# A change to a kernel

A Trainium2 kernel in raw Bass. Each change is traced through the code before it is run; then its result is given, and at the end why.

## The inputs

From the reference program:

~~~python
D_MODEL = 1024
BATCH = 1
SEQ = 256
DEPTH = 2
GRID_W = 64
CTX_LEN = 256
EPS = 1e-6
N_MOD = 6
CONV_W = 4
RG_HEADS = 6
RG_HEAD_DIM = 128
RG_WIDTH = RG_HEADS * RG_HEAD_DIM
RG_C = 8.0
FN_GROUPS = 4
FN_GROUP_DIM = 64
FN_WIDTH = FN_GROUPS * FN_GROUP_DIM
EVEN_IN = 2 * RG_WIDTH + FN_WIDTH
EVEN_MIX = RG_WIDTH + FN_WIDTH
ML_HEADS = 4
ML_HEAD_DIM = 128
ML_WIDTH = ML_HEADS * ML_HEAD_DIM
ML_CHUNK = 128
ML_N_GATES = 2 * 2 * ML_HEADS
ML_COLS = 4 * ML_WIDTH + ML_N_GATES
MLA_HEADS = 8
MLA_NOPE = 64
MLA_ROPE = 32
MLA_V = 64
MLA_Q_LORA = 384
MLA_KV_LORA = 256
MLA_WIDTH = MLA_HEADS * MLA_V
MLA_COLS = MLA_Q_LORA + MLA_KV_LORA + MLA_ROPE
ODD_IN = ML_COLS + MLA_COLS
ODD_MIX = ML_WIDTH + MLA_WIDTH
ATTN_BLOCK = 128
ROPE_THETA = 10000.0
PEER_HEADS = 8
PEER_KEY_DIM = 256
PEER_N_KEYS = 128
PEER_N_EXPERTS = PEER_N_KEYS * PEER_N_KEYS
PEER_TOPK = 16
PEER_BLOCK = 128
N_EVEN = (DEPTH + 1) // 2
N_ODD = DEPTH // 2
kernel_name = "hybrid_rglru_fnet_mlstm_mla_peer_dit"
~~~

The reference program's inputs, by name, type and shape:

~~~text
x: float32 [1, 256, 1024]
c: float32 [1, 1024]
ctx: float32 [1, 256, 1024]
c_ctx: float32 [1024]
mod_w: float32 [2, 1024, 6144]
mod_b: float32 [2, 6144]
norm_mix_g: float32 [2, 1024]
norm_ffn_g: float32 [2, 1024]
ev_w_in: float32 [1, 1024, 1792]
ev_w_out: float32 [1, 1024, 1024]
rg_conv_w: float32 [1, 4, 768]
rg_conv_b: float32 [1, 768]
rg_wa: float32 [1, 2, 6, 128, 128]
rg_ba: float32 [1, 2, 768]
rg_wx: float32 [1, 2, 6, 128, 128]
rg_bx: float32 [1, 2, 768]
rg_lam: float32 [1, 2, 768]
fn_w: float32 [1, 4, 64, 64]
fn_b: float32 [1, 256]
od_w_in: float32 [1, 1024, 2736]
od_w_out: float32 [1, 1024, 1024]
ml_conv_w: float32 [1, 4, 1024]
ml_conv_b: float32 [1, 1024]
ml_gate_b: float32 [1, 16]
ml_head_g: float32 [1, 512]
mla_q_norm_g: float32 [1, 384]
mla_w_uq: float32 [1, 384, 768]
mla_kv_norm_g: float32 [1, 256]
mla_w_ukv: float32 [1, 256, 1024]
peer_w_q: float32 [2, 1024, 2048]
peer_keys: float32 [2, 2, 8, 128, 128]
peer_u: float32 [2, 16384, 1024]
peer_v: float32 [2, 16384, 1024]
final_g: float32 [1024]
~~~

## The kernel

This version passes the check below. Parts that the changes do not touch are left out, as marked.

~~~python
import math
from contextlib import ExitStack
import concourse.bass as bass
import numpy as np
from concourse import mybir
ALU = mybir.AluOpType
ACT = mybir.ActivationFunctionType
F32 = mybir.dt.float32
I32 = mybir.dt.int32
U32 = mybir.dt.uint32
AX = mybir.AxisListType.X
P = 128
D = 1024
KT = D // P
SEG = 256
T = 2 * SEG
EPS = 1e-6
N_MOD = 6
CONV_W = 4
RG_H = 6
EV_J = 14
ML_H = 4
MLA_H = 8
NOPE, ROPE, VD = 64, 32, 64
QD = NOPE + ROPE
Q_LORA, KV_LORA = 384, 256
PH = 8
NK = 128
TOPK = 16
# ... lines 30 to 36 stand in the diff
GATE_ROWS = 100
HALF_ROWS = 36
GELU_C = 0.044715
GELU_S = math.sqrt(2.0 / math.pi)
def offsets(spec):
    out, at = {}, 0
    for name, *shape in spec:
        out[name] = (at, shape)
        at += math.prod(shape)
    return out, at
COLS, N_COLS = offsets([
    ("cond", KT, 2), ("mod_b", 2, N_MOD * KT), ("norm_g", 2, 2, KT), ("final_g", KT),
    ("rg_conv_w", RG_H, CONV_W), ("rg_conv_b", RG_H), ("rg_ba", 2, RG_H), ("rg_bx", 2, RG_H),
    ("rg_lam", 2, RG_H), ("fn_b", 2), ("ml_conv_w", 8, CONV_W), ("ml_conv_b", 8),
    ("ml_gate_b", 1), ("ml_head_g", ML_H), ("q_norm_g", Q_LORA // P), ("kv_norm_g", KV_LORA // P)])
CONSTS, N_CONSTS = offsets([
    ("ident", P), ("chan_dft", 2, P), ("time_dft", 2, 2, SEG), ("rope_cos", SEG),
    ("rope_sin", SEG), ("rope_swap", QD), ("causal", 2, 2, SEG), ("pick", 2 * ML_H, P),
    ("iota", TOPK)])
EVEN, N_EVEN = offsets([("rg_w", 2, 2, RG_H, P), ("fn_w", 2, 64)])
# ... lines 57 to 59 left out
    at, shape = table[name]
# ... lines 61 to 66 left out
class Steps:
    def __init__(self, engine, semaphore):
        self.engine, self.semaphore, self.n, self.base = engine, semaphore, 0, 0
    def __call__(self, instruction):
        self.n += 1
        instruction.then_inc(self.semaphore, 1)
        self.engine.wait_ge(self.semaphore, self.base + self.n)
class Norm:
    def __init__(self, name, sem, src, squares, bank, work, out, tokens, blocks, eps_of=None):
        self.src, self.squares, self.bank, self.work, self.out = src, squares, bank, work, out
        self.tokens, self.blocks = tokens, blocks
        self.squared = sem(f"{name}_squared")
        self.summed = sem(f"{name}_summed")
        self.mean = sem(f"{name}_mean")
        self.root = sem(f"{name}_root")
        self.scaled = sem(f"{name}_scaled")
        self.ready = sem(f"{name}_ready")
    def act_squares(self, act):
        for d in range(self.blocks):
            if d >= 2:
                act.wait_ge(self.summed, d - 1)
            act.activation(self.squares[:, d % 2, 0:self.tokens], self.src(d),
                           ACT.Square).then_inc(self.squared, 1)
    def pe_sums(self, pe, ones):
        for d in range(self.blocks):
            pe.wait_ge(self.squared, d + 1)
            pe.matmul(self.bank, ones, self.squares[:, d % 2, 0:self.tokens], start=(d == 0),
                      stop=(d == self.blocks - 1)).then_inc(self.summed, 1)
    def dve_mean(self, dve):
        dve.wait_ge(self.summed, self.blocks)
        dve.tensor_scalar(self.work, self.bank, 1.0 / (self.blocks * P), EPS, ALU.mult,
                          ALU.add).then_inc(self.mean, 1)
    def act_root(self, act):
        act.wait_ge(self.mean, 1)
        act.activation(self.work, self.work, ACT.Sqrt).then_inc(self.root, 1)
    def dve_scale(self, dve, steps):
        dve.wait_ge(self.root, 1)
        steps(dve.reciprocal(self.work, self.work))
        for d in range(self.blocks):
            dve.tensor_tensor(self.out(d), self.src(d), self.work, ALU.mult).then_inc(self.scaled, 1)
    def act_affine(self, act, parts, scale, shift):
        for d in range(self.blocks):
            act.wait_ge(self.scaled, d + 1)
            for n, part in enumerate(parts):
                at = self.out(d)[:, part]
                if shift is None:
                    last = act.activation(at, at, ACT.Copy, scale=scale(d, n))
                else:
                    last = act.activation(at, at, ACT.Identity, scale=scale(d, n), bias=shift(d, n))
            last.then_inc(self.ready, 1)
# ... lines 117 to 123 left out
        steps(dve.scalar_tensor_tensor(out=p, in0=p, scalar=1.0 / k, in1=z2, op0=ALU.add, op1=ALU.mult))
    steps(dve.scalar_tensor_tensor(out=p, in0=p, scalar=1.0, in1=z, op0=ALU.add, op1=ALU.mult))
    steps(dve.tensor_scalar(p, p, 2.0, None, ALU.mult))
def backbone(nc, hT0, cols_in, consts_in, mod_w, ev_in, ev_out, even_in, od, w_uq,
             w_uk, w_uv, od_out, peer_q, peer_keys, peer_u, peer_v, out):
    with ExitStack() as ctx:
# ... lines 130 to 132 left out
        def sem(name):
            phase_sems.append(nc.alloc_semaphore(name=name))
            return phase_sems[-1]
        def end_phase():
            nc.clear_and_free_semaphores(phase_sems)
            nc.all_engine_barrier()
            phase_sems.clear()
        ps = ctx.enter_context(nc.psum_tensor("banks", [P, 8, 512], F32))
        hT = sb("hT", [P, KT, T])
        uT = sb("uT", [P, KT, T])
        cols = sb("cols", [P, N_COLS])
        consts = sb("consts", [P, N_CONSTS])
        ones = sb("ones", [P, P])
        modc = sb("modc", [P, 2, N_MOD, KT, 2])
        gain = sb("gain", [P, 2, 2, KT, 2])
        squares = sb("squares", [P, 2, T])
        rms = sb("rms", [P, T])
        def col(name):
            return field(cols, COLS, name)
        def const(name):
            return field(consts, CONSTS, name)
# ... lines 154 to 335 stand in the diff
                                         op1=ALU.max).then_inc(lam_abs, 1)
                for n, b in enumerate(("rg_ba", "rg_bx")):
                    steps(dve.tensor_scalar(half_b[:, n], col(b).rearrange("p d h -> p (d h)"), 0.5,
                                            None, ALU.mult))
# ... lines 340 to 355 stand in the diff
                    for i in range(1, CONV_W):
                        last = dve.scalar_tensor_tensor(out=at, in0=xpad[:, h, :, i:i + SEG],
                                                        scalar=w[:, h, i:i + 1], in1=at, op0=ALU.mult,
                                                        op1=ALU.add)
# ... lines 360 to 398 stand in the diff
                        last = dve.scalar_tensor_tensor(
                            out=hT[:, n, segs[s]], in0=ps[:, BANK[n % 4], segs[s]],
                            scalar=modc[:, 0, 2, n, s:s + 1], in1=hT[:, n, segs[s]], op0=ALU.mult,
                            op1=ALU.add)
# ... lines 403 to 461 stand in the diff
                        pe.wait_ge(even_added, n - 3)
                    for k in range(KT):
                        last = pe.matmul(ps[:, BANK[n % 4], :], w_out[:, k, n * P:(n + 1) * P], mixT[:, k],
                                         start=(k == 0), stop=(k == KT - 1))
                    last.then_inc(even_out, 1)
        even_stack.close()
        end_phase()
        def peer(layer, first_token, tiles):
            name = f"peer{layer}"
            stack = ExitStack()
            def psb(what, shape, dt=F32):
                return stack.enter_context(nc.sbuf_tensor(f"{name}_{what}", shape, dt))
            def psem(what):
                return sem(f"{name}_{what}")
            segments = segs if first_token == 0 else [slice(0, SEG)]
            seg_of = 0 if first_token == 0 else 1
            n_tokens = tiles * P
# ... lines 479 to 510 left out
            dve_steps = psem("dve_steps")
# ... lines 512 to 529 left out
            norm = Norm(f"{name}_norm", sem, lambda d: hT[:, d, first_token:first_token + n_tokens],
# ... lines 531 to 534 left out
            with nc.Block() as block:
                @block.sync
                def _(sp_eng):
                    for c in range(4):
                        sp_eng.dma_start(w_q[:, c], peer_q[layer, c]).then_inc(w_q_loaded[c], 16)
                        if c == 0:
                            sp_eng.dma_start(keys[:], peer_keys[layer]).then_inc(keys_loaded, 16)
                @block.gpsimd
                def _(pool):
# ... lines 544 to 575 left out
                def _(act):
# ... lines 577 to 581 left out
                    def stage(t):
                        act.activation(xs[:], uT[:, :, tokens_of(t)], ACT.Copy).then_inc(staged, 1)
                    def take_q(n):
                        act.wait_ge(q_product, n + 1)
                        act.activation(q_sb[:].rearrange("p a b -> p (a b)"), q_ps, ACT.Copy).then_inc(q_taken, 1)
                    def take_scores(n, h):
                        act.wait_ge(scores_used, n + 1)
                        act.wait_ge(s_product, n + 1)
                        act.activation(scores[:, h].rearrange("p a b -> p (a b)"), s_ps, ACT.Copy).then_inc(s_taken, 1)
# ... lines 591 to 594 left out
                    def tile(t, more):
                        for j in range(PH):
# ... lines 597 to 601 left out
                            act.activation(gelu_t[:, 1], gelu_t[:, 0], ACT.Tanh, scale=GELU_S).then_inc(gelu_out, 1)
                            for k in range(TOPK):
# ... lines 604 to 613 left out
                                act.activation(diag[:, k], ident, ACT.Copy,
                                               scale=weight[:, j, k:k + 1]).then_inc(diag_ready, 1)
# ... lines 616 to 621 left out
                    act.wait_ge(norm.ready, KT)
# ... lines 623 to 632 left out
                def _(dve):
# ... lines 634 to 638 left out
                    def choice(chain, k, n, h, behind=True):
                        halves = [(scores[:, h, i], vals[:, i], ids[:, i]) for i in range(2)]
# ... lines 641 to 693 left out
                        else:
                            chain(dve.tensor_reduce(picked[:], hot[:], AX, ALU.add))
                            dve.scalar_tensor_tensor(out=expert[:, h], in0=picked[:, 0], scalar=float(NK),
                                                     in1=picked[:, 1], op0=ALU.mult,
                                                     op1=ALU.add).then_inc(expert_ready, 1)
                    def weigh(t, j):
                        dve.wait_ge(gelu_out, t * PH + (j + 1))
                        dve.scalar_tensor_tensor(out=weight[:, j], in0=gelu_t[:, 1], scalar=1.0, in1=xg[:],
                                                 op0=ALU.add, op1=ALU.mult).then_inc(weight_ready, 1)
# ... lines 703 to 755 left out
                def _(pe):
# ... lines 757 to 832 left out
        N_LAT = SEG
        width = dict(ODD_PARTS)
        part_at, at = {}, 0
# ... lines 836 to 846 left out
        at = 0
        PADDED = SEG + CONV_W - 1
        q_pad, at = view(work, at, ML_H, PADDED)
        k_pad, at = view(work, at, ML_H, 2, PADDED)
        after_pads = at
        v_tok, at = view(work, at, T // P, ML_H * P)
        o_tanh, at = view(work, at, ML_H, N_LAT)
        cq, at = view(work, at, Q_LORA // P, N_LAT)
        ckv, at = view(work, at, KV_LORA // P, T)
        k_rot, at = view(work, at, T)
        v_att, at = view(work, at, T // P, MLA_H * VD)
        g_in, g_forget = squares[:, 0], squares[:, 1]
        probs, at = view(work, 0, 2, T)
        h_sum, at = view(work, at, ML_H, N_LAT)
        cq_rms, at = view(work, at, N_LAT)
        den_abs, at = view(work, at, N_LAT)
        assert at <= after_pads
        base = part_at["v"]
        qs_ml, at = view(od_w, base, ML_H, N_LAT)
        ks_ml, at = view(od_w, at, ML_H, T)
        th, at = view(od_w, at, 2, T)
        chain_b, at = view(od_w, at, 8, T)
        assert at <= part_at["cq"]
        weights_ml, at = view(od_w, part_at["cq"], 2, T // P, N_LAT)
        k_att, at = view(od_w, at, 2, T)
        q_att, at = view(od_w, at, 2, N_LAT)
        q_raw, at = view(od_w, at, 2, N_LAT)
        q_sin, at = view(od_w, at, 2, N_LAT)
        c_col, at = view(od_w, at, T // P, HALF_ROWS)
        soft_a, at = view(od_w, at, 2, 4)
        h_rec, at = view(od_w, at, N_LAT)
# ... lines 878 to 880 left out
        mix2, at = view(uT_flat, 0, KT, N_LAT)
        probs_t, at = view(uT_flat, at, 2, T // P, N_LAT)
        part_loaded = {part: sem(f"od_{part}_loaded") for part, _ in ODD_PARTS}
        mla_loaded = sem("mla_weights_loaded")
        w_out2_loaded = sem("od_out_loaded")
        mix1 = Norm("mix1", sem, lambda d: hT[:, d, :], squares, ps[:, 0, :], rms[:],
                    lambda d: uT[:, d, :], T, KT)
        kv_norm = Norm("kv_norm", sem, lambda d: ckv[:, d], squares, ps[:, 0, :], rms[:],
                       lambda d: ckv[:, d], T, KV_LORA // P)
        q_norm = Norm("q_norm", sem, lambda d: cq[:, d], squares, ps[:, 7, 0:N_LAT], cq_rms,
# ... lines 891 to 918 left out
        dve_steps, act_steps = sem("odd_dve_steps"), sem("odd_act_steps")
# ... lines 920 to 923 left out
        with nc.Block() as block:
            @block.sync
            def _(sp_eng):
                for part in ("gates", "k", "q", "ckv", "krope", "cq", "v", "o"):
                    at = part_at[part]
                    sp_eng.dma_start(od_w[:, at:at + KT * width[part]],
                                     od[:, at:at + KT * width[part]]).then_inc(part_loaded[part], 16)
                sp_eng.dma_start(uv_w[:], w_uv.rearrange("p k h e -> p k (h e)")).then_inc(mla_loaded, 16)
                sp_eng.dma_start(uk_w[:], w_uk).then_inc(mla_loaded, 16)
                sp_eng.dma_start(uq_w[:], w_uq).then_inc(mla_loaded, 16)
                sp_eng.wait_ge(unit_out, unit_done["q", ML_H - 1])
                sp_eng.dma_start(w_out2, od_out).then_inc(w_out2_loaded, 16)
            @block.gpsimd
            def _(pool):
                for h in range(MLA_H):
                    if h == 0:
                        pool.wait_ge(key_ready, 1)
                    if h >= 2:
                        pool.wait_ge(att_scores, 2 * (h - 1))
                    pool.tensor_copy(k_att[NOPE:QD, h % 2], k_rot[NOPE:QD]).then_inc(k_rope_ready, 1)
            @block.scalar
            def _(act):
# ... lines 946 to 952 left out
                for n, (part, i) in enumerate(UNITS):
                    act.wait_ge(unit_out, n + 1)
                    bank = ps[:, BANK[n % 4], :]
                    if part == "gates":
                        act.activation(g_in[0:HALF_ROWS], bank[0:HALF_ROWS], ACT.Identity,
                                       bias=gate_b[0:HALF_ROWS])
                        last = act.activation(g_forget[0:HALF_ROWS], bank[64:GATE_ROWS], ACT.Identity,
                                              bias=gate_b[64:GATE_ROWS])
# ... lines 961 to 979 left out
                for n in range(2 * ML_H):
# ... lines 981 to 983 left out
                    size = T if n < ML_H else N_LAT
# ... lines 985 to 1029 left out
                for h in range(MLA_H):
                    for qt in range(2):
# ... lines 1032 to 1035 left out
                        act.activation(probs[:, qt], ps[:, 3 + qt, :], ACT.Exp, scale=ATT_SCALE,
                                       bias=soft_a[:, qt, 1:2], accum_out=soft_a[:, qt, 2:3]).then_inc(att_exp, 1)
# ... lines 1038 to 1051 left out
            def _(dve):
# ... lines 1053 to 1067 left out
                for n in range(2 * ML_H):
# ... lines 1069 to 1071 left out
                    if n < ML_H:
                        to = ks_ml[:, i].rearrange("p (s t) -> p s t", s=2)
                        src = lambda a: k4[:, i, :, a:a + SEG]
                    else:
                        to = qs_ml[:, i]
# ... lines 1077 to 1094 left out
                for s, first in ((0, 0.0), (1, B[back, 0:1])):
                    steps(dve.tensor_tensor_scan(
                        out=B[back, segs[s]][:, ::-1], data0=chain_b[back, 0, segs[s]][:, ::-1],
                        data1=chain_b[back, 3, segs[s]][:, ::-1], initial=first, op0=ALU.mult, op1=ALU.add))
# ... lines 1099 to 1102 left out
                M, C = chain_b[:, 6], chain_b[:, 5]
# ... lines 1104 to 1364 left out
        last_norm = Norm("last", sem, lambda d: hT[:, d, LAT], squares, ps[:, 0, 0:N_LAT],
                         rms[:, 0:N_LAT], lambda d: uT[:, d, LAT], N_LAT, KT)
        stored = sem("stored")
        dve_steps = sem("last_dve_steps")
        with nc.Block() as block:
            @block.scalar
            def _(act):
                last_norm.act_squares(act)
                last_norm.act_root(act)
                last_norm.act_affine(act, [slice(0, N_LAT)], lambda d, _: col("final_g")[:, d:d + 1], None)
            @block.vector
            def _(dve):
                steps = Steps(dve, dve_steps)
                last_norm.dve_mean(dve)
                last_norm.dve_scale(dve, steps)
            @block.tensor
            def _(pe):
                last_norm.pe_sums(pe, ones[:])
            @block.sync
            def _(sp_eng):
                for half in range(2):
                    blocks = slice(4 * half, 4 * half + 4)
                    sp_eng.wait_ge(last_norm.ready, 4 * half + 4)
                    sp_eng.dma_start(out[:, blocks], uT[:, blocks, LAT]).then_inc(stored, 16)
                sp_eng.wait_ge(stored, 32)
# ... lines 1390 to 1396 left out
        at, shape = CONSTS[name]
# ... lines 1398 to 1406 left out
    half = ROPE // 2
# ... lines 1408 to 1436 left out
        at, shape = COLS[name]
# ... lines 1438 to 1457 left out
        for kind in range(2):
# ... lines 1459 to 1462 left out
    at, _ = EVEN["fn_w"]
# ... lines 1464 to 1466 left out
    parts, at = {}, 0
# ... lines 1468 to 1470 left out
    gates = w[:, at:at + 16].reshape(D, 2, 2, ML_H)
# ... lines 1472 to 1479 left out
    for kind in range(2):
# ... lines 1481 to 1523 left out
~~~

## The check

Each version is built for the chip and then run in the instruction-level simulator with its race detector on. The run must end, and the outputs must be finite and agree with the reference within bounds. A version can fail by a data race, a semaphore race, a deadlock, NaN or inf, wrong values, a read of memory that it has not written, or a refusal by the build. The simulator fills memory that was never written with NaN and refuses most reads of bytes that still belong to an earlier tile.

## Change 1, to the kernel above

~~~diff
--- before.py
+++ after.py
@@ -30,7 +30,7 @@
 SLOTS = PH * TOPK
 PIECE_J = 4
 PIECES = 2 * N_MOD * KT // PIECE_J
-MOD_RING = 3
+MOD_RING = 2
 U_RING, V_RING = 8, 4
 LAG = 20
 NEG = -3.0e38
@@ -154,182 +154,168 @@
         ident = const("ident")
         loaded = sem("tables_loaded")
         ones_set = sem("ones_set")
-        mod_steps = sem("mod_steps")
         dve_steps = sem("even_dve_steps")
         act_steps = sem("even_act_steps")
         even_stack = ExitStack()
         def esb(name, shape):
             return even_stack.enter_context(nc.sbuf_tensor(name, shape, F32))
         w_in = esb("ev_w_in", [P, 7, KT, 2 * P])
-        w_out = esb("ev_w_out", [P, KT, D])
         even_w = esb("even_w", [P, N_EVEN])
         silu = esb("silu", [P, KT, 2])
-        early = esb("early", [P, MOD_RING * KT * PIECE_J * P])
+        mod_ring = esb("mod_ring", [P, MOD_RING, KT, PIECE_J * P])
+        mod_rows = esb("mod_rows", [2, 2, PIECE_J * P])
+        mixer = esb("even_mixer", [P, 10908])
         def view(base, at, *shape):
             n = math.prod(shape)
             names = "abcd"[:len(shape)]
             return base[:, at:at + n].rearrange(
                 f"p ({' '.join(names)}) -> p {' '.join(names)}",
                 **{x: s for x, s in zip(names, shape)}), at + n
-        mod_ring, _ = view(early, 0, MOD_RING, KT, PIECE_J * P)
         at = 0
-        xpad, at = view(early, at, RG_H, 2, SEG + CONV_W - 1)
-        h_fwd, _ = view(early, 0, RG_H, T)
-        xc, at = view(early, at, RG_H, T)
-        gate, at = view(early, at, RG_H, T)
-        xf, at = view(early, at, 2, T)
-        dft_w, at = view(early, at, 2, 2, P)
-        sp, at = view(early, at, 8, 2 * RG_H)
-        half_b, at = view(early, at, 2, 2 * RG_H)
+        xpad, at = view(mixer, at, RG_H, 2, SEG + CONV_W - 1)
+        decay_fwd, _ = view(mixer, 0, RG_H, T)
+        xc, at = view(mixer, at, RG_H, T)
+        gate, at = view(mixer, at, RG_H, T)
+        w_out, _ = view(mixer, 0, KT, D)
+        xf, at = view(mixer, at, 2, T)
+        dft_w, at = view(mixer, at, 2, 2, P)
+        sp, at = view(mixer, at, 8, 2 * RG_H)
+        half_b, at = view(mixer, at, 2, 2 * RG_H)
+        assert at <= 10908 and KT * D <= RG_H * (2 * (SEG + CONV_W - 1) + 2 * T)
         w_in_flat = w_in[:, :, :, :].rearrange("p a b c -> p (a b c)")
         at = 0
-        decay_t, at = view(w_in_flat, at, RG_H, T)
-        drive, at = view(w_in_flat, at, RG_H, T)
-        root_t, at = view(w_in_flat, at, RG_H, T)
-        decay, at = view(w_in_flat, at, RG_H, T)
+        root, at = view(w_in_flat, at, RG_H, T)
+        h_fwd, at = view(w_in_flat, at, RG_H, T)
+        assert at <= (RG_H // 2) * KT * 2 * P
+        h_back, at = view(w_in_flat, at, RG_H, T)
+        decay_back, at = view(w_in_flat, at, RG_H, T)
         xw, at = view(w_in_flat, at, 4, 2, 2 * P)
         mixT = uT
+        segs = [slice(0, SEG), slice(SEG, T)]
+        BANK = [1, 2, 3, 4]
+        FIRST = 2 * 2
+        UNITS0 = [("proj", j) for j in range(RG_H + 1)]
+        for h in range(RG_H):
+            UNITS0 += [("gate", 0, h, 0), ("gate", 0, h, 1), ("proj", RG_H + 1 + h)]
+        UNITS0 += [("proj", EV_J - 1)] + [("chan", n) for n in range(8)] + [("time", n) for n in range(4)]
+        UNITS0 += [("gate", 1, h, kind) for h in range(RG_H) for kind in range(2)]
+        unit0 = {u: n + 1 for n, u in enumerate(UNITS0)}
+        AFTER = {("proj", RG_H + 1 + i): 1 for i in range(RG_H + 1)}
+        AFTER.update({("chan", 7): 1, ("time", 3): 1, ("gate", 1, 2, 1): 2})
         piece_loaded = [sem(f"mod_piece_loaded{r}") for r in range(MOD_RING)]
-        piece_used = sem("mod_piece_used")
+        rows_out, rows_taken, mod_turned = sem("mod_rows_out"), sem("mod_rows_taken"), sem("mod_turned")
         w_in_loaded = [sem(f"ev_w_in_loaded{c}") for c in range(7)]
         w_out_loaded = sem("ev_w_out_loaded")
-        cond_tanh = sem("cond_tanh")
-        silu_ready = sem("silu_ready")
-        mod_ready = sem("mod_ready")
+        h_loaded, even_w_loaded = sem("hT_loaded"), sem("even_w_loaded")
+        consts_loaded = sem("consts_loaded")
+        cond_tanh, silu_ready, mod_ready = sem("cond_tanh"), sem("silu_ready"), sem("mod_ready")
+        mix0 = Norm("mix0", sem, lambda d: hT[:, d, :], squares, ps[:, 0, :], rms[:],
+                    lambda d: uT[:, d, :], T, KT)
+        unit0_out, unit0_taken = sem("even_unit_out"), sem("even_unit_taken")
+        pads_set = sem("even_pads_set")
+        xc_ready = sem("xc_ready")
+        lam_exp, lam_abs, sp_ready = sem("lam_exp"), sem("lam_abs"), sem("softplus_ready")
+        roots, root_used = sem("rg_roots"), sem("rg_root_used")
+        small_product, dft_w_ready = sem("dft_w_product"), sem("dft_w_ready")
+        mix_ready = sem("rg_mix_ready")
+        even_out, even_added = sem("even_out_product"), sem("even_added")
         mod_ps = ps[:, 7, 0:2 * N_MOD * KT * 2]
+        rows_ps = [ps[0:2, 5, :], ps[0:2, 6, :]]
+        GROUP = RG_H // 2
         with nc.Block() as block:
             @block.sync
             def _(sp_eng):
+                def piece(i):
+                    if i >= MOD_RING:
+                        sp_eng.wait_ge(rows_out, i + 1 - MOD_RING)
+                    sp_eng.dma_start(mod_ring[:, i % MOD_RING], mod_w[i]).then_inc(
+                        piece_loaded[i % MOD_RING], 16)
                 sp_eng.dma_start(cols[:], cols_in).then_inc(loaded, 16)
-                for r in range(MOD_RING):
-                    sp_eng.dma_start(mod_ring[:, r], mod_w[r]).then_inc(piece_loaded[r], 16)
-                sp_eng.dma_start(hT[:], hT0).then_inc(loaded, 16)
-                sp_eng.dma_start(consts[:], consts_in).then_inc(loaded, 16)
-                sp_eng.dma_start(even_w[:], even_in).then_inc(loaded, 16)
+                piece(0)
+                piece(1)
+                sp_eng.dma_start(hT[:], hT0).then_inc(h_loaded, 16)
+                sp_eng.dma_start(consts[:], consts_in).then_inc(consts_loaded, 16)
                 for c in range(7):
+                    if c in (0, 1):
+                        piece(2 + c)
                     sp_eng.dma_start(w_in[:, c], ev_in[c]).then_inc(w_in_loaded[c], 16)
-                sp_eng.dma_start(w_out[:], ev_out).then_inc(w_out_loaded, 16)
-                with sp_eng.Fori(1, PIECES // MOD_RING) as it:
-                    for r in range(MOD_RING):
-                        sp_eng.wait_ge(piece_used, it * MOD_RING + (r + 1 - MOD_RING))
-                        sp_eng.dma_start(
-                            mod_ring[:, r],
-                            mod_w[bass.ds(it * MOD_RING + r, 1)].rearrange("o p a b -> p (o a) b")
-                        ).then_inc(piece_loaded[r], 16)
+                    if c == 2:
+                        sp_eng.dma_start(even_w[:], even_in).then_inc(even_w_loaded, 16)
+                for i in range(FIRST, PIECES):
+                    piece(i)
+                sp_eng.wait_ge(mix_ready, RG_H)
+                sp_eng.dma_start(w_out, ev_out).then_inc(w_out_loaded, 16)
             @block.scalar
             def _(act):
-                act.wait_ge(loaded, 64)
+                steps = Steps(act, act_steps)
+                def take_rows(i):
+                    act.wait_ge(rows_out, i + 1)
+                    act.activation(mod_rows[:, i % 2], rows_ps[i % 2], ACT.Copy).then_inc(rows_taken, 1)
+                act.wait_ge(loaded, 16)
                 act.activation(silu[:], col("cond"), ACT.Tanh, scale=0.5).then_inc(cond_tanh, 1)
+                act.wait_ge(lam_abs, 1)
+                act.activation(sp[:, 1], sp[:, 1], ACT.Exp, scale=-1.0).then_inc(lam_exp, 1)
+                take_rows(0)
+                take_rows(1)
+                act.wait_ge(h_loaded, 16)
+                mix0.act_squares(act)
+                take_rows(2)
+                take_rows(3)
+                mix0.act_root(act)
+                act.wait_ge(mod_ready, 1)
+                mix0.act_affine(act, segs, lambda d, s: gain[:, 0, 0, d, s:s + 1],
+                                lambda d, s: modc[:, 0, 0, d, s:s + 1])
+                act.wait_ge(pads_set, 1)
+                act.wait_ge(sp_ready, 1)
+                next_piece = FIRST
+                for n, (kind, i, *rest) in enumerate(UNITS0):
+                    act.wait_ge(unit0_out, n + 1)
+                    bank = ps[:, BANK[n % 4], :]
+                    if kind == "proj" and i < RG_H:
+                        act.activation(xpad[:, i, :, 2:2 + SEG], bank.rearrange("p (s t) -> p s t", s=2),
+                                       ACT.Copy).then_inc(unit0_taken, 1)
+                    elif kind == "proj" and i < 2 * RG_H:
+                        act.activation(gate[:, i - RG_H], bank, ACT.Gelu_apprx_tanh).then_inc(unit0_taken, 1)
+                    elif kind == "proj":
+                        act.activation(xf[:, i - 2 * RG_H], bank, ACT.Copy).then_inc(unit0_taken, 1)
+                    elif kind == "chan":
+                        act.activation(xw[:, i % 4, i // 4], bank[:, 0:2 * P], ACT.Copy).then_inc(unit0_taken, 1)
+                    elif kind == "time":
+                        act.activation(mixT[:, RG_H + i // 2, segs[i % 2]], bank[:, 0:SEG], ACT.Identity,
+                                       bias=col("fn_b")[:, i // 2:i // 2 + 1]).then_inc(unit0_taken, 1)
+                    else:
+                        d, (h, which) = i, rest
+                        c = RG_H * d + h
+                        if d == 1 and which == 0:
+                            act.wait_ge(root_used, h // GROUP + 1)
+                        if which == 0:
+                            act.activation(root[:, h], bank, ACT.Tanh, scale=0.5,
+                                           bias=half_b[:, 0, c:c + 1]).then_inc(unit0_taken, 1)
+                            act.wait_ge(unit0_taken, n + 1)
+                            to = decay_fwd if d == 0 else decay_back
+                            steps(act.activation(to[:, h], root[:, h], ACT.Exp,
+                                                 scale=sp[:, 6, c:c + 1], bias=sp[:, 6, c:c + 1]))
+                            steps(act.activation(root[:, h], root[:, h], ACT.Tanh,
+                                                 scale=sp[:, 7, c:c + 1], bias=sp[:, 7, c:c + 1]))
+                        else:
+                            act.activation((h_fwd if d == 0 else h_back)[:, h], bank, ACT.Tanh, scale=0.5,
+                                           bias=half_b[:, 1, c:c + 1]).then_inc(unit0_taken, 1)
+                            if h % GROUP == GROUP - 1:
+                                hs = root[:, h + 1 - GROUP:h + 1]
+                                act.activation(hs, hs, ACT.Sqrt, scale=0.25).then_inc(roots, 1)
+                    for _ in range(AFTER.get(UNITS0[n], 0)):
+                        take_rows(next_piece)
+                        next_piece += 1
+                for i in range(next_piece, PIECES):
+                    take_rows(i)
             @block.vector
             def _(dve):
-                steps = Steps(dve, mod_steps)
+                steps = Steps(dve, dve_steps)
                 dve.memset(ones[:], 1.0).then_inc(ones_set, 1)
                 dve.wait_ge(cond_tanh, 1)
                 steps(dve.scalar_tensor_tensor(out=silu[:], in0=silu[:], scalar=1.0, in1=col("cond"),
                                                op0=ALU.add, op1=ALU.mult))
                 dve.tensor_scalar(silu[:], silu[:], 0.5, None, ALU.mult).then_inc(silu_ready, 1)
-                dve.wait_ge(piece_used, PIECES)
-                m = modc[:].rearrange("p l w k s -> p (l w k) s")
-                steps(dve.tensor_tensor(
-                    m, mod_ps.rearrange("p (a s) -> p a s", s=2),
-                    col("mod_b").rearrange("p l a -> p (l a)").unsqueeze(2).to_broadcast([P, 2 * N_MOD * KT, 2]),
-                    ALU.add))
-                for l in range(2):
-                    for half in range(2):
-                        last = dve.scalar_tensor_tensor(
-                            out=gain[:, l, half], in0=modc[:, l, 3 * half + 1], scalar=1.0,
-                            in1=col("norm_g")[:, l, half].unsqueeze(2).to_broadcast([P, KT, 2]),
-                            op0=ALU.add, op1=ALU.mult)
-                        last.then_inc(mod_ready, 1)
-            @block.tensor
-            def _(pe):
-                pe.wait_ge(silu_ready, 1)
-                with pe.Fori(0, PIECES // MOD_RING) as it:
-                    for r in range(MOD_RING):
-                        pe.wait_ge(piece_loaded[r], it * 16 + 16)
-                        for jj in range(PIECE_J):
-                            to = mod_ps[:, bass.ds((it * MOD_RING + r) * (2 * PIECE_J) + 2 * jj, 2)]
-                            for k in range(KT):
-                                last = pe.matmul(to, mod_ring[:, r, k, jj * P:(jj + 1) * P],
-                                                 silu[:, k], start=(k == 0), stop=(k == KT - 1))
-                        last.then_inc(piece_used, 1)
-                pe.wait_ge(mod_ready, 4)
-        mix0 = Norm("mix0", sem, lambda d: hT[:, d, :], squares, ps[:, 0, :], rms[:],
-                    lambda d: uT[:, d, :], T, KT)
-        projected = sem("even_projected")
-        taken = sem("even_taken")
-        pads_set = sem("even_pads_set")
-        xc_ready = sem("xc_ready")
-        lam_exp = sem("lam_exp")
-        lam_abs = sem("lam_abs")
-        sp_ready = sem("softplus_ready")
-        gate_product = sem("gate_product")
-        gate_taken = sem("gate_taken")
-        roots = sem("rg_roots")
-        direction_done = sem("rg_direction_done")
-        fourier_product = sem("fourier_product")
-        dft_w_ready = sem("dft_w_ready")
-        xw_ready = sem("xw_ready")
-        y_four_ready = sem("fourier_out_ready")
-        mix_ready = sem("rg_mix_ready")
-        even_out = sem("even_out_product")
-        even_added = sem("even_added")
-        segs = [slice(0, SEG), slice(SEG, T)]
-        BANK = [1, 2, 3, 4]
-        with nc.Block() as block:
-            @block.scalar
-            def _(act):
-                steps = Steps(act, act_steps)
-                mix0.act_squares(act)
-                mix0.act_root(act)
-                mix0.act_affine(act, segs, lambda d, s: gain[:, 0, 0, d, s:s + 1],
-                                lambda d, s: modc[:, 0, 0, d, s:s + 1])
-                act.wait_ge(lam_abs, 1)
-                act.activation(sp[:, 1], sp[:, 1], ACT.Exp, scale=-1.0).then_inc(lam_exp, 1)
-                act.wait_ge(pads_set, 1)
-                for j in range(EV_J):
-                    act.wait_ge(projected, j + 1)
-                    bank = ps[:, BANK[j % 4], :]
-                    if j < RG_H:
-                        last = act.activation(xpad[:, j, :, 2:2 + SEG],
-                                              bank.rearrange("p (s t) -> p s t", s=2), ACT.Copy)
-                    elif j < 2 * RG_H:
-                        last = act.activation(gate[:, j - RG_H], bank, ACT.Gelu_apprx_tanh)
-                    else:
-                        last = act.activation(xf[:, j - 2 * RG_H], bank, ACT.Copy)
-                    last.then_inc(taken, 1)
-                act.wait_ge(sp_ready, 1)
-                def gates(d):
-                    for n in range(2 * RG_H):
-                        h, kind = n // 2, n % 2
-                        act.wait_ge(gate_product, 2 * RG_H * d + n + 1)
-                        bank = ps[:, BANK[n % 4], :]
-                        i = RG_H * d + h
-                        if kind == 0:
-                            act.activation(decay_t[:, h], bank, ACT.Tanh, scale=0.5,
-                                           bias=half_b[:, 0, i:i + 1]).then_inc(gate_taken, 1)
-                            act.wait_ge(gate_taken, 2 * RG_H * d + n + 1)
-                            steps(act.activation(decay_t[:, h], decay_t[:, h], ACT.Tanh,
-                                                 scale=sp[:, 7, i:i + 1], bias=sp[:, 7, i:i + 1]))
-                        else:
-                            act.activation(drive[:, h], bank, ACT.Tanh, scale=0.5,
-                                           bias=half_b[:, 1, i:i + 1]).then_inc(gate_taken, 1)
-                    act.activation(root_t, decay_t, ACT.Sqrt).then_inc(roots, 1)
-                gates(0)
-                for n in range(8):
-                    act.wait_ge(fourier_product, 2 + n)
-                    act.activation(xw[:, n % 4, n // 4], ps[:, 5 + n % 2, 0:2 * P],
-                                   ACT.Copy).then_inc(xw_ready, 1)
-                for n in range(4):
-                    j, s = n // 2, n % 2
-                    act.wait_ge(fourier_product, 10 + n)
-                    act.activation(mixT[:, RG_H + j, segs[s]], ps[:, 5 + n % 2, 0:SEG], ACT.Identity,
-                                   bias=col("fn_b")[:, j:j + 1]).then_inc(y_four_ready, 1)
-                act.wait_ge(direction_done, 1)
-                gates(1)
-            @block.vector
-            def _(dve):
-                steps = Steps(dve, dve_steps)
                 lam = col("rg_lam").rearrange("p d h -> p (d h)")
                 steps(dve.tensor_scalar(sp[:, 0], lam, -1.0, 0.0, ALU.mult, ALU.max))
                 dve.scalar_tensor_tensor(out=sp[:, 1], in0=lam, scalar=-1.0, in1=lam, op0=ALU.mult,
@@ -340,16 +326,32 @@
                 steps(dve.memset(xpad[:, :, :, 0:2], 0.0))
                 steps(dve.memset(dft_w[:], 0.0))
                 dve.memset(xpad[:, :, :, 2 + SEG:], 0.0).then_inc(pads_set, 1)
-                mix0.dve_mean(dve)
-                mix0.dve_scale(dve, steps)
                 dve.wait_ge(lam_exp, 1)
                 softplus_tail(dve, steps, sp[:, 1], sp[:, 2], sp[:, 3], sp[:, 4])
                 steps(dve.tensor_tensor(sp[:, 4], sp[:, 4], sp[:, 0], ALU.add))
+                steps(dve.tensor_scalar(sp[:, 6], sp[:, 4], -4.0, None, ALU.mult))
                 dve.tensor_scalar(sp[:, 7], sp[:, 4], 2.0, None, ALU.mult).then_inc(sp_ready, 1)
+                mix0.dve_mean(dve)
+                mix0.dve_scale(dve, steps)
+                def take_modulation(layer, which, halves):
+                    size = which.stop - which.start
+                    at = (layer * N_MOD + which.start) * KT
+                    steps(dve.tensor_tensor(
+                        modc[:, layer, which].rearrange("p w k s -> p (w k) s"),
+                        mod_ps.rearrange("p (a s) -> p a s", s=2)[:, at:at + size * KT],
+                        col("mod_b")[:, layer, which.start * KT:which.stop * KT].unsqueeze(2).to_broadcast(
+                            [P, size * KT, 2]), ALU.add))
+                    for half in halves:
+                        dve.scalar_tensor_tensor(
+                            out=gain[:, layer, half], in0=modc[:, layer, 3 * half + 1], scalar=1.0,
+                            in1=col("norm_g")[:, layer, half].unsqueeze(2).to_broadcast([P, KT, 2]),
+                            op0=ALU.add, op1=ALU.mult).then_inc(mod_ready, 1)
+                dve.wait_ge(mod_turned, FIRST)
+                take_modulation(0, slice(0, 2), (0,))
                 dve.wait_ge(pads_set, 1)
                 w = col("rg_conv_w")
                 for h in range(RG_H):
-                    dve.wait_ge(taken, h + 1)
+                    dve.wait_ge(unit0_taken, unit0["proj", h])
                     at = xc[:, h].rearrange("p (s t) -> p s t", s=2)
                     steps(dve.tensor_scalar(at, xpad[:, h, :, 0:SEG], w[:, h, 0:1],
                                             col("rg_conv_b")[:, h:h + 1], ALU.mult, ALU.add))
@@ -360,39 +362,42 @@
                         if i < CONV_W - 1:
                             steps(last)
                     last.then_inc(xc_ready, 1)
-                dve.wait_ge(fourier_product, 1)
-                small = ps[:, 5, 0:256].rearrange("p (j m e) -> p j m e", j=2, m=2)
+                dve.wait_ge(small_product, 1)
+                small = ps[:, 0, 0:256].rearrange("p (j m e) -> p j m e", j=2, m=2)
                 for g in range(2):
                     rows = slice(64 * g, 64 * g + 64)
                     dve.tensor_copy(dft_w[rows, :, :, 64 * g:64 * g + 64], small[rows]).then_inc(dft_w_ready, 1)
-                def direction(d):
-                    xc_all, out_h = xc[:], (h_fwd if d == 0 else root_t)
-                    dve.wait_ge(gate_taken, 2 * RG_H * (d + 1))
-                    steps(dve.scalar_tensor_tensor(out=drive, in0=drive, scalar=1.0, in1=xc_all,
-                                                   op0=ALU.add, op1=ALU.mult))
-                    dve.wait_ge(roots, d + 1)
-                    steps(dve.tensor_scalar(decay, decay_t, 1.0, None, ALU.add))
-                    steps(dve.reciprocal(decay, decay))
-                    steps(dve.tensor_tensor(drive, drive, root_t, ALU.mult))
-                    steps(dve.tensor_tensor(drive, drive, decay, ALU.mult))
-                    steps(dve.tensor_scalar(decay, decay, 2.0, -1.0, ALU.mult, ALU.add))
-                    for h in range(RG_H):
+                def direction(d, group):
+                    hs = slice(GROUP * group, GROUP * group + GROUP)
+                    state, decay = (h_fwd, decay_fwd) if d == 0 else (h_back, decay_back)
+                    dve.wait_ge(unit0_taken, unit0["gate", d, hs.stop - 1, 1])
+                    steps(dve.scalar_tensor_tensor(out=state[:, hs], in0=state[:, hs], scalar=1.0,
+                                                   in1=xc[:, hs], op0=ALU.add, op1=ALU.mult))
+                    dve.wait_ge(roots, 2 * d + group + 1)
+                    dve.tensor_tensor(state[:, hs], state[:, hs], root[:, hs], ALU.mult).then_inc(root_used, 1)
+                    dve.wait_ge(root_used, 2 * d + group + 1)
+                    steps(dve.scalar_tensor_tensor(out=state[:, hs], in0=decay[:, hs], scalar=1.0,
+                                                   in1=state[:, hs], op0=ALU.add, op1=ALU.mult))
+                    for h in range(hs.start, hs.stop):
                         if d == 0:
-                            steps(dve.tensor_tensor_scan(out=out_h[:, h], data0=decay[:, h],
-                                                         data1=drive[:, h], initial=0.0,
+                            steps(dve.tensor_tensor_scan(out=state[:, h], data0=decay[:, h],
+                                                         data1=state[:, h], initial=0.0,
                                                          op0=ALU.mult, op1=ALU.add))
                         else:
-                            for s, first in ((0, 0.0), (1, out_h[:, h, 0:1])):
+                            for s, first in ((0, 0.0), (1, state[:, h, 0:1])):
+                                at = state[:, h, segs[s]][:, ::-1]
                                 steps(dve.tensor_tensor_scan(
-                                    out=out_h[:, h, segs[s]][:, ::-1], data0=decay[:, h, segs[s]][:, ::-1],
-                                    data1=drive[:, h, segs[s]][:, ::-1], initial=first,
-                                    op0=ALU.mult, op1=ALU.add))
-                direction(0)
-                dve.memset(sp[:, 5], 0.0).then_inc(direction_done, 1)
-                direction(1)
+                                    out=at, data0=decay[:, h, segs[s]][:, ::-1], data1=at,
+                                    initial=first, op0=ALU.mult, op1=ALU.add))
+                for d in range(2):
+                    for group in range(2):
+                        direction(d, group)
                 for h in range(RG_H):
-                    steps(dve.tensor_tensor(root_t[:, h], root_t[:, h], h_fwd[:, h], ALU.add))
-                    dve.tensor_tensor(mixT[:, h], root_t[:, h], gate[:, h], ALU.mult).then_inc(mix_ready, 1)
+                    steps(dve.tensor_tensor(h_back[:, h], h_back[:, h], h_fwd[:, h], ALU.add))
+                    dve.tensor_tensor(mixT[:, h], h_back[:, h], gate[:, h], ALU.mult).then_inc(mix_ready, 1)
+                dve.wait_ge(mod_turned, PIECES)
+                take_modulation(0, slice(2, N_MOD), (1,))
+                take_modulation(1, slice(0, N_MOD), (0, 1))
                 for n in range(KT):
                     dve.wait_ge(even_out, n + 1)
                     for s in range(2):
@@ -403,59 +408,83 @@
                     last.then_inc(even_added, 1)
             @block.tensor
             def _(pe):
-                pe.wait_ge(ones_set, 1)
-                mix0.pe_sums(pe, ones[:])
-                for j in range(EV_J):
-                    if j % 2 == 0:
-                        pe.wait_ge(w_in_loaded[j // 2], 16)
-                    if j >= 4:
-                        pe.wait_ge(taken, j - 3)
+                def turn_rows(i):
+                    pe.wait_ge(rows_taken, i + 1)
+                    for jj in range(PIECE_J):
+                        at = 2 * (PIECE_J * i + jj)
+                        last = pe.transpose(mod_ps[:, at:at + 2], mod_rows[:, i % 2, jj * P:(jj + 1) * P],
+                                            ident[0:2, 0:2])
+                    last.then_inc(mod_turned, 1)
+                def piece(i):
+                    pe.wait_ge(piece_loaded[i % MOD_RING], 16 * (i // MOD_RING + 1))
+                    if i >= 2:
+                        pe.wait_ge(rows_taken, i - 1)
                     for k in range(KT):
-                        if j == 0:
-                            pe.wait_ge(mix0.ready, k + 1)
-                        last = pe.matmul(ps[:, BANK[j % 4], :], w_in[:, j // 2, k, j % 2 * P:j % 2 * P + P],
-                                         uT[:, k], start=(k == 0), stop=(k == KT - 1))
-                    last.then_inc(projected, 1)
+                        last = pe.matmul(rows_ps[i % 2], silu[:, k], mod_ring[:, i % MOD_RING, k],
+                                         start=(k == 0), stop=(k == KT - 1))
+                    last.then_inc(rows_out, 1)
+                    if i not in (0, FIRST):
+                        turn_rows(i - 1)
+                pe.wait_ge(silu_ready, 1)
+                pe.wait_ge(consts_loaded, 16)
+                for i in range(FIRST):
+                    piece(i)
+                    if i == 1:
+                        pe.wait_ge(ones_set, 1)
+                        mix0.pe_sums(pe, ones[:])
+                turn_rows(FIRST - 1)
+                pe.wait_ge(even_w_loaded, 16)
+                pe.wait_ge(mix0.mean, 1)
                 for j in range(2):
                     for m in range(2):
-                        last = pe.matmul(ps[:, 5, (2 * j + m) * 64:(2 * j + m) * 64 + 64],
+                        last = pe.matmul(ps[:, 0, (2 * j + m) * 64:(2 * j + m) * 64 + 64],
                                          const("chan_dft")[:, m], field(even_w, EVEN, "fn_w")[:, j],
                                          start=True, stop=True)
-                last.then_inc(fourier_product, 1)
+                last.then_inc(small_product, 1)
                 rg_w = field(even_w, EVEN, "rg_w")
-                def gates(d):
-                    for n in range(2 * RG_H):
-                        h, kind = n // 2, n % 2
-                        if n >= 4 or d == 1:
-                            pe.wait_ge(gate_taken, 2 * RG_H * d + n - 3)
-                        pe.matmul(ps[:, BANK[n % 4], :], rg_w[:, kind, d, h], xc[:, h], start=True,
-                                  stop=True).then_inc(gate_product, 1)
-                pe.wait_ge(taken, EV_J)
-                pe.wait_ge(xc_ready, RG_H)
-                gates(0)
-                pe.wait_ge(dft_w_ready, 2)
-                for n in range(8):
-                    j, tt = n // 4, n % 4
-                    if n >= 2:
-                        pe.wait_ge(xw_ready, n - 1)
-                    pe.matmul(ps[:, 5 + n % 2, 0:2 * P], xf[:, j, tt * P:(tt + 1) * P],
-                              dft_w[:, j].rearrange("p m e -> p (m e)"), start=True,
-                              stop=True).then_inc(fourier_product, 1)
-                pe.wait_ge(xw_ready, 8)
-                for n in range(4):
-                    j, s = n // 2, n % 2
-                    if n >= 2:
-                        pe.wait_ge(y_four_ready, n - 1)
-                    for tl in range(2):
-                        for m in range(2):
-                            last = pe.matmul(ps[:, 5 + n % 2, 0:SEG], xw[:, 2 * s + tl, j, m * P:(m + 1) * P],
-                                             const("time_dft")[:, m, tl], start=(tl + m == 0),
-                                             stop=(tl + m == 2))
-                    last.then_inc(fourier_product, 1)
-                gates(1)
-                pe.wait_ge(gate_taken, 4 * RG_H)
+                next_piece = FIRST
+                for n, (kind, i, *rest) in enumerate(UNITS0):
+                    bank = ps[:, BANK[n % 4], :]
+                    if n >= 4:
+                        pe.wait_ge(unit0_taken, n - 3)
+                    if kind == "proj":
+                        if i % 2 == 0:
+                            pe.wait_ge(w_in_loaded[i // 2], 16)
+                        for k in range(KT):
+                            if i == 0:
+                                pe.wait_ge(mix0.ready, k + 1)
+                            last = pe.matmul(bank, w_in[:, i // 2, k, i % 2 * P:i % 2 * P + P], uT[:, k],
+                                             start=(k == 0), stop=(k == KT - 1))
+                    elif kind == "gate":
+                        h, which = rest
+                        if (i, which) == (0, 0):
+                            pe.wait_ge(xc_ready, h + 1)
+                        last = pe.matmul(bank, rg_w[:, which, i, h], xc[:, h], start=True, stop=True)
+                    elif kind == "chan":
+                        if i == 0:
+                            pe.wait_ge(dft_w_ready, 2)
+                            pe.wait_ge(unit0_taken, unit0["proj", EV_J - 1])
+                        j, tt = i // 4, i % 4
+                        last = pe.matmul(bank[:, 0:2 * P], xf[:, j, tt * P:(tt + 1) * P],
+                                         dft_w[:, j].rearrange("p m e -> p (m e)"), start=True, stop=True)
+                    else:
+                        if i == 0:
+                            pe.wait_ge(unit0_taken, unit0["chan", 7])
+                        j, s = i // 2, i % 2
+                        for tl in range(2):
+                            for m in range(2):
+                                last = pe.matmul(bank[:, 0:SEG], xw[:, 2 * s + tl, j, m * P:(m + 1) * P],
+                                                 const("time_dft")[:, m, tl], start=(tl + m == 0),
+                                                 stop=(tl + m == 2))
+                    last.then_inc(unit0_out, 1)
+                    for _ in range(AFTER.get(UNITS0[n], 0)):
+                        piece(next_piece)
+                        next_piece += 1
+                for i in range(next_piece, PIECES):
+                    piece(i)
+                turn_rows(PIECES - 1)
+                pe.wait_ge(unit0_taken, len(UNITS0))
                 pe.wait_ge(w_out_loaded, 16)
-                pe.wait_ge(y_four_ready, 4)
                 pe.wait_ge(mix_ready, RG_H)
                 for n in range(KT):
                     if n >= 4:
~~~

### Trace

1. Hunks in order.
- MOD_RING goes from 3 to 2.
- The setup replaces `early` with `mod_ring`, `mod_rows` [2,2,512] and `mixer`. `w_out` becomes a view of `mixer`. `root`, `h_fwd`, `h_back`, `decay_back` and `xw` alias `w_in`.
- Two blocks become one. SP, ACT, DVE and PE use new semaphores (`rows_out`, `rows_taken`, `mod_turned`, `unit0_out`, `unit0_taken`, `root_used`). PSUM use: banks 1-4 units, 5-6 rows, 7 turned modulation, 0 norm and `small`.
- DVE: conv waits on `unit0`, `dft_w` is fed from bank 0, `direction` works by group, modulation is taken in two parts.
- PE: pieces, transposes and one unit list.

2. Sizes. `mixer`: xpad 6*2*259 = 3108, xc and gate 3072 each (9252), xf 1024, dft_w 512, sp 96, half_b 24, so 10908 exactly. `w_out` needs 8192 <= 9252. `w_in` has 14336: root to 3072, h_fwd to 6144, h_back to 9216, decay_back to 12288, xw to 14336. New phase storage is 57344+12800+64+32768+4096+43632 = 150704 bytes; the old was 57344+32768+12800+64+49152 = 152128. Space shrinks.

3. Operand legality. The row product has `silu[:, k]` [128,2] stationary and `mod_ring[:, r, k]` [128,512] moving into `ps[0:2, 5, :]`, one full bank. The transpose takes [2,128] with `ident[0:2, 0:2]` into [128,2], fp32 to fp32. The Trainium skill's PSUM page has one matmul output fit one bank and fp32 transposes write their input dtype; both hold. ACT takes scale and bias as [P,1] columns.

4. Does the ring of pieces lose data? Piece i waits `rows_out >= i-1`, that is, the product of piece i-2 is done. Piece 2 waits 1, piece 3 waits 2, piece 23 waits 22. PE waits `16 * (i // 2 + 1)`: piece 23 waits 192. One DMA at most is in flight per semaphore, so each wait has one meaning. Clean.

5. Does `mod_rows[:, i % 2]` get overwritten before its transpose? `take_rows(i)` waits `rows_out >= i+1`. `turn_rows(i-2)` is issued in `piece(i-1)`, ahead of the product of piece i. For i=2, turn 0 is in piece 1. For i=5, turn 3 stands after the first loop. For i=6, turn 4 is in piece 5. The tensor engine page states that matmuls complete in program order, so the count covers the transposes. PE refills rows bank i%2 after `rows_taken >= i-1`, so the copy of i-2 is finished. Clean; skipping at i = 4 is matched by the separate `turn_rows(FIRST - 1)`, and the total is 24.

6. Startup order for deadlock. SP: cols, pieces 0 and 1, hT, consts; piece 2 waits `rows_out` 1. PE needs `silu_ready` (ACT tanh after `loaded` 16, then DVE) and consts, both issued already. ACT waits `lam_abs`, which DVE gives after silu. PE piece 0, piece 1, then turn 0 with `rows_taken` 1. ACT takes 0 and 1, then squares; PE sums. ACT takes 2 and 3; PE pieces 2, 3 and turns 1, 2, 3. DVE: `lam_exp`, softplus, mean, scale, `mod_turned` 4. ACT root, then `mod_ready` 1, affine. Nothing in that chain waits on something later. `FIRST` = 4 pieces give 16 columns = slice(0,2) * KT, as needed by gain half 0.

7. Does bank 7 collide between DVE's first modulation read and later transposes? The next transpose, turn 4, comes inside piece 5, after unit projections. Projection 0 waits `mix0.ready`, which ACT gives after `act.wait_ge(mod_ready, 1)`, which follows DVE's read of bank 7 through `steps`. Ordered. The last reads wait `mod_turned` 24, after which PE writes bank 7 no more. Bank 0: `small` is written after `pe.wait_ge(mix0.mean, 1)`, so DVE has read the sums.

8. Units: 7 + 18 + 1 + 8 + 4 + 12 = 50. PE before unit n waits `unit0_taken >= n-3`, freeing bank n%4; unit 4 waits 1, unit 49 waits 46. ACT increments it once per unit, in the instruction that reads the bank. AFTER gives 7+1+1+2 = 11 pieces, 4..14; the tails run 15..23. At ("gate",1,2,1) PE does two pieces: the second's turn needs ACT's take of the first, which follows a unit already produced. Both engines use the same list, so no cycle.

9. Aliases of `w_in`. `root` and `h_fwd` cover chunks 0-2, read by projections 0-5; the first gate is unit index 7, after those. `h_back` and `decay_back` are first written in direction 1, after all projections. `xw` sits in chunk 6, read by projection 13, which precedes chan 0. PE order plus `unit0_out` covers each.

10. Alias `decay_fwd` over `xpad`: head h takes 512h..512h+512; xpad[h] begins at 518h. The overlap is with heads h-1 and h only, head h+1 starting at 518h+518. PE's gate (0,h,0) waits `xc_ready >= h+1`, and ACT writes after that product. For h=5: 2560..3072 against xpad 4 (to 2590) and 5, both convolved. Clean.

11. Reuse of `root`. ACT for d=1 waits `root_used >= h // 3 + 1`; DVE gives 1 and 2 after multiplying each group of direction 0. `roots` is 2d+group+1 in the order ACT issues them. In-place Exp, then Tanh, is separated by `steps`; Sqrt runs after the group's steps. DVE waits the taken count of the group's last input gate, which follows the Exp steps on ACT, a strict FIFO engine.

12. Values. With th = tanh(2 sp (t+1)), a = exp(-4 sp (t+1)) = 2/(1+th) - 1, so a+1 = 2/(1+th). The old drive is (1+t) xc sqrt(th)/(1+th); the new one is (1+t) xc * 0.5 sqrt(th) * (a+1), equal. The scan writes over data1: is an element read after it is overwritten? Output and data1 are the same pattern, so element i is consumed before its own write and never read again. `initial=state[:, h, 0:1]` is written by a waited step and lies in the other segment.

13. `w_out` load waits `mix_ready` 6. By then DVE has read gate, decay_fwd and xc; PE's last read of xc precedes the input gates that DVE waited for. mixT = uT: Fourier blocks 6-7 and heads 0-5 are written after every projection. PE's output waits `unit0_taken` 50, `mix_ready` and `w_out_loaded`. The rest of `modc` and the rest of `gain` are written after `mod_turned` 24, before the residual adds, with `steps` on modc. `dft_w_ready`, `even_w_loaded` and `consts_loaded` are each waited for before their reads.

14. Weighing. No access is left unordered, no buffer is read before its named writer, and the arithmetic agrees. The riskiest new access is the DVE read of bank 7 during setup beside later transposes, closed by `act.wait_ge(mod_ready, 1)` feeding `mix0.ready`. The next is the `decay_fwd` overlay, closed by `pe.wait_ge(xc_ready, h + 1)`. What remains is the builder's treatment of the in-place scan and of the small transpose. The forecast is a pass.

Verdict before the run: it passes the check (chance of passing: 87 in 100).

### Result

The version passed the check.

## Why change 1 passed

A near version was refused by the build:

~~~text
ValueError: I-114 (InstTensorCopy): ins[0], tensor 'banks', is in PSUM, which the Pool engine (nc.gpsimd) cannot read or write, and the compiler refuses it. Issue this instruction on nc.vector or nc.scalar, or give it a tensor in SBUF
  line 1541, in kernel: backbone(nc, out=out, **args)
  line 248, in backbone: @block.gpsimd
  line 252, in _: pool.tensor_copy(mod_rows[:, i % 2], rows_ps).then_inc(rows_taken, 1)
~~~

From that version to this one:

~~~diff
--- before.py
+++ after.py
@@ -221,5 +221,5 @@
         even_out, even_added = sem("even_out_product"), sem("even_added")
         mod_ps = ps[:, 7, 0:2 * N_MOD * KT * 2]
-        rows_ps = ps[0:2, 6, :]
+        rows_ps = [ps[0:2, 5, :], ps[0:2, 6, :]]
         GROUP = RG_H // 2
         with nc.Block() as block:
@@ -246,18 +246,20 @@
                 sp_eng.wait_ge(mix_ready, RG_H)
                 sp_eng.dma_start(w_out, ev_out).then_inc(w_out_loaded, 16)
-            @block.gpsimd
-            def _(pool):
-                for i in range(PIECES):
-                    pool.wait_ge(rows_out, i + 1)
-                    pool.tensor_copy(mod_rows[:, i % 2], rows_ps).then_inc(rows_taken, 1)
             @block.scalar
             def _(act):
                 steps = Steps(act, act_steps)
+                def take_rows(i):
+                    act.wait_ge(rows_out, i + 1)
+                    act.activation(mod_rows[:, i % 2], rows_ps[i % 2], ACT.Copy).then_inc(rows_taken, 1)
                 act.wait_ge(loaded, 16)
                 act.activation(silu[:], col("cond"), ACT.Tanh, scale=0.5).then_inc(cond_tanh, 1)
                 act.wait_ge(lam_abs, 1)
                 act.activation(sp[:, 1], sp[:, 1], ACT.Exp, scale=-1.0).then_inc(lam_exp, 1)
+                take_rows(0)
+                take_rows(1)
                 act.wait_ge(h_loaded, 16)
                 mix0.act_squares(act)
+                take_rows(2)
+                take_rows(3)
                 mix0.act_root(act)
                 act.wait_ge(mod_ready, 1)
@@ -266,4 +268,5 @@
                 act.wait_ge(pads_set, 1)
                 act.wait_ge(sp_ready, 1)
+                next_piece = FIRST
                 for n, (kind, i, *rest) in enumerate(UNITS0):
                     act.wait_ge(unit0_out, n + 1)
@@ -301,4 +304,9 @@
                                 hs = root[:, h + 1 - GROUP:h + 1]
                                 act.activation(hs, hs, ACT.Sqrt, scale=0.25).then_inc(roots, 1)
+                    for _ in range(AFTER.get(UNITS0[n], 0)):
+                        take_rows(next_piece)
+                        next_piece += 1
+                for i in range(next_piece, PIECES):
+                    take_rows(i)
             @block.vector
             def _(dve):
@@ -356,5 +364,5 @@
                     last.then_inc(xc_ready, 1)
                 dve.wait_ge(small_product, 1)
-                small = ps[:, 5, 0:256].rearrange("p (j m e) -> p j m e", j=2, m=2)
+                small = ps[:, 0, 0:256].rearrange("p (j m e) -> p j m e", j=2, m=2)
                 for g in range(2):
                     rows = slice(64 * g, 64 * g + 64)
@@ -410,11 +418,11 @@
                 def piece(i):
                     pe.wait_ge(piece_loaded[i % MOD_RING], 16 * (i // MOD_RING + 1))
-                    if i > 0:
-                        pe.wait_ge(rows_taken, i)
+                    if i >= 2:
+                        pe.wait_ge(rows_taken, i - 1)
                     for k in range(KT):
-                        last = pe.matmul(rows_ps, silu[:, k], mod_ring[:, i % MOD_RING, k],
+                        last = pe.matmul(rows_ps[i % 2], silu[:, k], mod_ring[:, i % MOD_RING, k],
                                          start=(k == 0), stop=(k == KT - 1))
                     last.then_inc(rows_out, 1)
-                    if i > 0:
+                    if i not in (0, FIRST):
                         turn_rows(i - 1)
                 pe.wait_ge(silu_ready, 1)
@@ -427,7 +435,8 @@
                 turn_rows(FIRST - 1)
                 pe.wait_ge(even_w_loaded, 16)
+                pe.wait_ge(mix0.mean, 1)
                 for j in range(2):
                     for m in range(2):
-                        last = pe.matmul(ps[:, 5, (2 * j + m) * 64:(2 * j + m) * 64 + 64],
+                        last = pe.matmul(ps[:, 0, (2 * j + m) * 64:(2 * j + m) * 64 + 64],
                                          const("chan_dft")[:, m], field(even_w, EVEN, "fn_w")[:, j],
                                          start=True, stop=True)
~~~

The step that could most easily have broken is moving each row product out of PSUM. The matmul writes `rows_ps[i % 2]`, a slice of `ps`, the PSUM tensor "banks", and the transpose needs those rows in SBUF as `mod_rows`. The copy stands in the scalar block: `act.activation(mod_rows[:, i % 2], rows_ps[i % 2], ACT.Copy).then_inc(rows_taken, 1)`.

The near version did this with `pool.tensor_copy(mod_rows[:, i % 2], rows_ps)`. The build refused that instruction, I-114, naming `ins[0]`, tensor 'banks', on the Pool engine. The deciding rule comes from that message; the Trainium skill's PSUM page agrees that GpSimd has no access to PSUM, while ScalarE may read it.

With the copies on ACT, their place in the queue matters. `take_rows(0)` and `take_rows(1)` stand before `mix0.act_squares(act)`, `take_rows(2)` and `take_rows(3)` right after it, takes 4 to 14 follow the units through `AFTER`, the table that PE also uses, and takes 15 to 23 stand after the unit loop. PE may refill a bank only after `pe.wait_ge(rows_taken, i - 1)`. Two banks let PE issue the next product before the previous rows are taken. Since rows now use bank 5, `small` moved to bank 0, guarded by `pe.wait_ge(mix0.mean, 1)`. No run without these guards is shown.

The trace in hindsight. The forecast was right. One detail in step 11 is false: the Exp is not in place, since `act.activation(to[:, h], root[:, h], ACT.Exp,` reads `root` and writes `decay_fwd` or `decay_back`; only the Tanh and the Sqrt are in place, and the order that step 11 draws from `steps` still holds. Steps 5, 6 and 8 decided it: the order of copies, turns and refills, the startup chain, and the shared count of 11 interleaved pieces, 4 to 14, with 15 to 23 at the end. Recounted, 10908 floats, 150704 against 152128 bytes, 50 units and the wait of 192 all hold.

Step 3 checked operand shapes, the transpose and ACT's scale and bias, but did not ask whether the engine copying `rows_ps` can reach PSUM. That is the legality question on which the build refused the near version.

Step 14's open doubts are settled for the build and simulator: the in-place scan and the [2,128] transpose were accepted. The pass settles nothing about the chip.

To carry over. When a change adds a copy out of a matmul's PSUM bank, check first that the issuing engine can read PSUM; then check that the copy's place in that engine's queue fits the producer's order and its bank-reuse wait.
